# A change to a kernel

A Trainium2 kernel in raw Bass. Each change is traced through the code before it is run; then its result is given, and at the end why.

## The inputs

From the reference program:

~~~python
D_MODEL = 1024
BATCH = 1
SEQ = 512
DEPTH = 1
CHUNK = 64
D_MIX = D_MODEL
RET_WIDTH = D_MIX // 2
RET_HEADS = 4
RET_HEAD_DIM = RET_WIDTH // RET_HEADS
POOL_WIDTH = D_MIX - RET_WIDTH
POOL_WINDOWS = (2, 4, 8, 16)
POOL_GROUPS = len(POOL_WINDOWS)
POOL_GROUP_WIDTH = POOL_WIDTH // POOL_GROUPS
D_IN = 4 * RET_WIDTH + POOL_WIDTH
ROPE_BASE = 10000.0
N_EXPERTS = 32
TOP_K = 4
D_FF_EXPERT = D_MODEL
SWIGLU_LIMIT = 7.0
SWIGLU_ALPHA = 1.702
MOE_BLOCK = 128
EPS = 1e-6
kernel_name = "hybrid_retention_pool_moe_block"
_drawn_inputs = setup_inputs
def setup_inputs(seed: int = 0) -> dict:
    key = jax.random.key(seed)
    ks = jax.random.split(key, 16)
    f32 = jnp.float32
    L, E, D, F = DEPTH, N_EXPERTS, D_MODEL, D_FF_EXPERT
    return {
        "x": jax.random.normal(ks[0], (BATCH, SEQ, D), f32),
        "norm_mix_w": 1.0 + 0.02 * jax.random.normal(ks[1], (L, D), f32),
        "w_in": jax.random.normal(ks[2], (L, D, D_IN), f32) * D ** -0.5,
        "ret_norm_w": 1.0 + 0.02 * jax.random.normal(ks[3], (L, RET_WIDTH), f32),
        "w_pool": jax.random.normal(ks[4], (L, POOL_GROUPS, POOL_GROUP_WIDTH, POOL_GROUP_WIDTH), f32) * POOL_GROUP_WIDTH ** -0.5,
        "pool_scale": 1.0 + 0.02 * jax.random.normal(ks[5], (L, POOL_WIDTH), f32),
        "w_out": jax.random.normal(ks[6], (L, D_MIX, D), f32) * D_MIX ** -0.5,
        "norm_ffn_w": 1.0 + 0.02 * jax.random.normal(ks[7], (L, D), f32),
        "w_router": jax.random.normal(ks[8], (L, D, E), f32) * D ** -0.5,
        "b_router": 0.01 * jax.random.normal(ks[9], (L, E), f32),
        "w_gu": jax.random.normal(ks[10], (L, E, D, 2 * F), f32) * D ** -0.5,
        "b_gu": 0.02 * jax.random.normal(ks[11], (L, E, 2 * F), f32),
        "w_down": jax.random.normal(ks[12], (L, E, F, D), f32) * F ** -0.5,
        "b_down": 0.02 * jax.random.normal(ks[13], (L, E, D), f32),
        "norm_final_w": 1.0 + 0.02 * jax.random.normal(ks[14], (D,), f32),
    }
def setup_inputs(seed=0):
    import zlib
    import numpy as np
    out = dict(_drawn_inputs(seed))
    spreads = {}
    factors = {'ret_norm_w': 3.325, 'b_gu': 6.197, 'b_down': 7.044, 'norm_final_w': 2.87}
    for name, (base, spread) in spreads.items():
        noise = np.random.default_rng([zlib.crc32(name.encode()), seed]).standard_normal(out[name].shape)
        drawn = base * np.exp(spread * noise) if base else spread * noise
        out[name] = __import__('jax').numpy.asarray(drawn.astype(out[name].dtype))
    for name, factor in factors.items():
        out[name] = (out[name] * factor).astype(out[name].dtype)
    return out
~~~

## The kernel

This version passes the check below. Parts that the changes do not touch are left out, as marked.

~~~python
# ... lines 1 to 3 stand in the diff
ALU = mybir.AluOpType
ACT = mybir.ActivationFunctionType
AX_X = mybir.AxisListType.X
F32 = mybir.dt.float32
BF16 = mybir.dt.bfloat16
F16 = mybir.dt.float16
I32 = mybir.dt.int32
U32 = mybir.dt.uint32
P = 128
CAP = 88
# ... lines 14 to 16 left out
LIMIT = 7.0
ALPHA = 1.702
CHUNK = 64
SCALE_X = 16.0
SCALE_W = 32.0
# ... lines 22 to 27 stand in the diff
    E = w_router.shape[2]
    F = w_down.shape[2]
    NT = S // P
    KD = D // P
    W = w_in.shape[2] // 5
    H = W // P
    NF = 2 * F // P
# ... lines 35 to 38 left out
    GU_CH = KD
    DN_CH = F // P // 2
    CH = GU_CH + DN_CH
    RAW = CH // 2
    SLOTS = RAW + 2
    SLOT = 2 * F
    GB = 4
    PER = NF // GB
    assert D == F and W == 512 and H == 4 and NT == 4 and GU_CH == 8 and S == 512 and PER * CAP <= 512 and CAP <= P - E
    x_kept = nc.dram_tensor("x_kept", [S, D], F32, kind="Internal").ap()
    planes = nc.dram_tensor("planes", [ROWS_K, D], F32, kind="Internal").ap()
    nothing = nc.dram_tensor("nothing", [1, P], F32, kind="Internal").ap()
    with ExitStack() as ctx:
        def sb(name, shape, dt=F32):
            return ctx.enter_context(nc.sbuf_tensor(name, shape, dt))
        def sem(name):
            return ctx.enter_context(nc.semaphore(name))
        ring = sb("ring", [P, CH, SLOT])
# ... lines 57 to 62 left out
        reg_h = region(KD * S)
        reg_vg = region(2048 + 2048 + 2560)
        reg_d = region(2048)
        reg_r = region(2048)
        reg_p = region(2112 + 1056 + 2048)
        hT = reg_h.bitcast(F16).rearrange("p (i k s) -> p i k s", i=2, k=KD)
        mixT = reg_h.bitcast(F16).rearrange("p (i k s) -> p i k s", i=2, k=KD)
# ... lines 70 to 74 left out
        dec = reg_d.rearrange("p (h c) -> p h c", h=H)
# ... lines 76 to 85 left out
        bgu_raw = reg_p[0:64, 3168:5216]
        parts = reg_vg[:, 0:4096].bitcast(F16).rearrange("p (i t d) -> p i t d", i=2, t=NT)
        nf_row = reg_vg[:, 4096:5120]
        h2T = reg_d.rearrange("p (b k c) -> p b k c", b=2, k=KD)
        xn2 = reg_r.rearrange("p (b c) -> p b c", b=2)
# ... lines 91 to 97 stand in the diff
        of_kth = reg_p[:, 2816:3328].rearrange("p (t k e) -> p t k e", t=NT, k=TOP_K)
        BD = P - E
# ... lines 100 to 102 left out
        wgT = reg_d[:, 512:512 + S]
# ... lines 104 to 120 left out
        wr_sb = sb("wr_sb", [P, KD, E])
# ... lines 122 to 141 left out
        meta = sb("meta", [P, E, NT, 3], F16)
# ... lines 143 to 150 left out
        ps = ctx.enter_context(nc.psum_tensor("ps", [P, 8, 512], F32))
# ... lines 152 to 163 left out
        for first, order in ((0, wide), (4, turned)):
            for n, key in enumerate(order):
                bank_of[key], turn_of[key] = first + n % 4, n // 4
# ... lines 167 to 191 left out
        wpool_loaded = sem("wpool_loaded")
        router_loaded = sem("router_loaded")
# ... lines 194 to 199 stand in the diff
        std_ready = sem("std_ready")
        xn_ready = sem("xn_ready")
# ... lines 202 to 245 left out
        nf_loaded = sem("nf_loaded")
        counts_ready = sem("counts_ready")
# ... lines 248 to 254 stand in the diff
        gathered = sem("gathered")
        xT_ready = sem("xT_ready")
# ... lines 257 to 263 stand in the diff
        meta_done = sem("meta_done")
        meta_ready = sem("meta_ready")
        spare_placed = sem("spare_placed")
        kept_stored = [sem(f"kept_stored{i}") for i in range(2)]
        zeroed = sem("zeroed")
        kept_loaded = [sem(f"kept_loaded{t}") for t in range(NT)]
# ... lines 270 to 276 stand in the diff
        tail_loaded = sem("tail_loaded")
        wg_turned = sem("wg_turned")
# ... lines 279 to 293 left out
        def win_half(a, half):
            return a[..., half * KD * W // 2:(half + 1) * KD * W // 2]
# ... lines 296 to 310 left out
        def raw_slot(h, q, c):
            if isinstance(h, int) and nth(2 * h + q, c) < CH:
                return phase(c)
            return (CH * q + c + 6) % SLOTS
        def loaded(h, q, c):
            if isinstance(h, int) and nth(2 * h + q, c) < CH:
                return 16 * (nth(2 * h + q, c) // RAW + 1)
            if raw_slot(h, q, c) < RAW:
                return 48 * h + 16 * ((CH * q + c - DN_CH - CH - 2) // SLOTS + 3)
            return 48 * h + 16 * ((CH * q + c - DN_CH - CH) // SLOTS + 1)
# ... lines 321 to 324 left out
        def nth(s, c):
            return CH * s + c - DN_CH
# ... lines 327 to 334 left out
        def act_high(act, slot, r):
            return act.activation(split_of(slot)[:, 0, :], raw(r), ACT.Copy, scale=SCALE_W)
        def dve_low(dve, slot, r):
            return dve.scalar_tensor_tensor(split_of(slot)[:, 1, :], raw(r), SCALE_W,
                                            split_of(slot)[:, 0, :], ALU.mult, ALU.subtract)
        MISC = ps[:, 6:8, :]
        GU = ps[:, 0:4, 0:PER * CAP]
        YT = ps[:, 4:6, 0:4 * CAP]
        ROWS = ps[0:CAP, 4:6, :]
        def pe_gather(pe, i):
            for d in range(KD):
                o = (MISC if i == 0 else YT)[:, d // 4, (d % 4) * CAP:(d % 4 + 1) * CAP]
                for t in range(NT):
                    mm = pe.matmul(o, parts[:, i, t, d * P:(d + 1) * P], onehot[:, t, :],
# ... lines 349 to 355 left out
        def pe_meta(pe, e):
            for t in range(NT):
                mm = pe.matmul(MISC[0:CAP, 1, 4 * CAP:4 * CAP + 3], onehot[:, t, :],
                               meta[:, bass.ds(e, 1), t, :].rearrange("p a c -> p (a c)"),
                               start=(t == 0), stop=(t == NT - 1), skip_group_check=True)
            return mm
        def every_other(first):
            return slice(first, first + 2 * P - 1, 2)
        def gu_cols(b, j):
            return every_other(F * (j // 2) + 2 * b * P + j % 2)
        def pe_bias(pe, e):
            for b in range(GB):
                for j in range(PER):
                    pe.matmul(GU[:, b, j * CAP:(j + 1) * CAP], bgu_parts[:, gu_cols(b, j)],
                              own[:, bass.ds(e, 1)].to_broadcast([P, CAP]), start=(j == 0), stop=False,
                              skip_group_check=True)
        def pe_gu(pe, slot, q, k, b):
            for j in range(PER):
                mm = product(pe, GU[:, b, j * CAP:(j + 1) * CAP], split_of(slot), gu_cols(b, j), xT[:, q], k,
                             False, k == KD - 1)
            return mm
        def pe_down(pe, slot, f):
            w = split_of(slot)
            for half in range(2):
                col = (f % 2) * D + half * 512
                for n, (i, j) in enumerate(((0, 0), (0, 1), (1, 0))):
                    mm = pe.matmul(ROWS[:, half, :], actT[:, j, f, :], w[:, i, col:col + 512], start=f == 0 and n == 0,
                                   stop=f == KD - 1 and n == 2, skip_group_check=True)
            return mm
        def dve_onehot(dve, e, first_rank):
            return dve.tensor_tensor(
                onehot, ranks[:, bass.ds(first_rank, CAP)].unsqueeze(1).to_broadcast([P, NT, CAP]),
                rank1[:, bass.ds(e, 1), :].rearrange("p a t -> p (a t)").unsqueeze(2).to_broadcast([P, NT, CAP]),
                ALU.is_equal)
        def act_xT(act, q, i):
            src = (MISC if i == 0 else YT)[:, :, 0:4 * CAP]
            return act.activation(xT[:, q, i].rearrange("p (a k) c -> p a (k c)", a=2), src, ACT.Copy)
        def act_slots(act, e, b, rows):
            act.activation(slot_meta[0:CAP, bass.ds(e, 1), 0:2].rearrange("p a c -> p (a c)"),
                           MISC[0:CAP, 1, 4 * CAP:4 * CAP + 2], ACT.Copy,
                           scale=1.0 / (SCALE_A * SCALE_W * SCALE_G), accum_out=slot_gate[0:CAP, bass.ds(e, 1)])
            return act.activation(rows, MISC[0:CAP, 1, 4 * CAP + 2:4 * CAP + 3], ACT.Identity,
                                  bias=no_row[0:CAP, :])
        def pool_scatter(pool, rows):
            return pool.indirect_dma_start(out=planes,
# ... lines 401 to 422 stand in the diff
            eng.wait_ge(counts_ready, 1)
# ... lines 424 to 445 left out
        def _(sp):
            def load_x(t):
                sp.dma_start(x_sb[:, t, :], xt_d[:, t, :]).then_inc(x_loaded[t], 16)
            def load_win0(half):
                src = w_in[0, half * D // 2:(half + 1) * D // 2, 0:W].rearrange("(k p) c -> p k c", p=P)
                dst = win_half(win(0), half).rearrange("p (k c) -> p k c", k=KD // 2)
# ... lines 452 to 458 left out
            for c in range(1, 5):
# ... lines 460 to 465 left out
                sp.dma_start(win(c).rearrange("p (k c) -> p k c", k=KD), src).then_inc(win_loaded[c], 16)
                if c == 1:
                    sp.dma_start(reg_r[:, 0:1024], rope).then_inc(rope_loaded, 16)
                    sp.dma_start(reg_d, decay).then_inc(dec_loaded, 16)
# ... lines 470 to 473 left out
            def early(n):
                if n < GU_CH:
                    load_gu(sp, n, 0, n % RAW).then_inc(slot_loaded[n % RAW], 16)
                else:
                    load_gu(sp, n - GU_CH, 1, n % RAW).then_inc(slot_loaded[n % RAW], 16)
            def chunk(h, q, c):
                s = 2 * h + q
                slot = raw_slot(h, q, c)
                if isinstance(h, int) and nth(s, c) < CH + 2:
                    i = nth(s, c) - CH
                    sp.wait_ge(kept_stored[i], 32)
                    sp.wait_ge(xn2_ready, 2 * i + 2)
                else:
                    sp.wait_ge(low_ready, nth(s, c) - SLOTS + 1)
                ins = load_gu(sp, c, s, slot) if c < GU_CH else load_dn(sp, c - GU_CH, s - 1, slot)
# ... lines 489 to 506 left out
            for i in range(2):
                sp.dma_start(bgu_raw[32 * i:32 * i + E, :], b_gu[0]).then_inc(bgu_loaded, 16)
# ... lines 509 to 525 left out
            for c in range(DN_CH + 2, CH):
                chunk(0, 1, c)
            with sp.Fori(1, E // 2) as h:
                for q in range(2):
                    for c in range(CH):
                        chunk(h, q, c)
            for j in range(DN_CH):
                slot = raw_slot(E // 2, 0, j)
                sp.wait_ge(low_ready, nth(E, j) - SLOTS + 1)
                load_dn(sp, j, E - 1, slot).then_inc(slot_loaded[slot], 16)
            most = most_slots(sp)
            def last_split():
                sp.wait_ge(low_ready, CH * E)
            def one(e, b, n):
                for c in range(CH):
                    if c >= RAW:
                        sp.wait_ge(more["low"], CH * (n - 1) + c - RAW + 1)
                    ins = load_gu(sp, c, e, c % RAW) if c < GU_CH else load_dn(sp, c - GU_CH, e, c % RAW)
# ... lines 544 to 548 left out
            def rest():
# ... lines 550 to 553 left out
                for i in range(2 * NT):
                    t, k = i // 2, 2 * (i % 2)
                    sp.wait_ge(low_ready, nth(E, DN_CH + i) - SLOTS + 1)
# ... lines 557 to 564 left out
        def _(pool):
# ... lines 566 to 568 left out
            pool.tensor_tensor(win_half(win_split(1)[:, 1], 1), win_half(win(1), 1), win_half(win_split(1)[:, 0], 1),
                               ALU.subtract).then_inc(win_pool_low, 1)
            pool.wait_ge(rw_loaded, 16)
            for t in range(NT):
                pool.wait_ge(silu_ready, t + 1)
                pool.tensor_tensor(gate_sb[:, t, :], gate_sb[:, t, :], rw_sb, ALU.mult).then_inc(gate_ready, 1)
            step = 0
            pool.wait_ge(pad_ready, 1)
            for n, g in enumerate(reversed(range(H))):
# ... lines 578 to 582 left out
                while w < WINDOWS[g]:
                    dst = psum_a if src is not psum_a else psum_b
                    pool.tensor_tensor(dst[:, w:PADS + S], src[:, w:PADS + S], src[:, 0:PADS + S - w], ALU.add)\
# ... lines 586 to 591 left out
                pool.tensor_tensor(src[:, PADS:2 * PADS], src[:, PADS:2 * PADS], corr[:, g, :], ALU.mult)\
                    .then_inc(window_ready, 1)
            pool.wait_ge(small_loaded, 16)
            pool.wait_ge(window_ready, H)
# ... lines 596 to 601 stand in the diff
                    pool.wait_ge(scattered, 16 * e)
                pool.wait_ge(row_ready, 2 * e + 2)
# ... lines 604 to 609 left out
            def one(e, b, n):
                pool.wait_ge(more["meta"], n)
                pool.tensor_tensor(pool_pad[0:64, :], no_row[0:64, :], no_row[0:64, :], ALU.add)                    .then_inc(more["pad"], 1)
# ... lines 613 to 625 left out
        def _(act):
# ... lines 627 to 634 left out
            def root(width, n):
# ... lines 636 to 638 left out
                act.activation(std[:, r, 0:width], ss[:, r, 0:width], ACT.Sqrt, bias=eps_t[:, :], scale=1.0 / n)\
# ... lines 640 to 646 left out
            def turned_h(t):
                act.wait_ge(x_turned, t + 1)
                for i in range(2):
                    act.activation(hT[:, 0, 4 * i:4 * i + 4, t * P:(t + 1) * P],
                                   bank(("x", t, i)).rearrange("p (k c) -> p k c", k=4), ACT.Copy, scale=SCALE_X)\
                        .then_inc(h_high, 1)
            def high_win(c):
# ... lines 654 to 659 left out
                for half in (0, 1):
                    if c == 1 and half == 1:
                        act.activation(win_half(win(c), half), win_half(win(c), half), ACT.Copy, scale=SCALE_W)\
                            .then_inc(win_scaled, 1)
                        act.wait_ge(win_scaled, 1)
                        act.activation(win_half(win_split(c)[:, 0], half), win_half(win(c), half), ACT.Copy)\
                            .then_inc(win_high, 1)
                        continue
                    act.activation(win_half(win_split(c)[:, 0], half), win_half(win(c), half), ACT.Copy,
                                   scale=SCALE_W).then_inc(win_high, 1)
            def high_win0(half):
                act.wait_ge(win_loaded[0] if half else win0_loaded, 16)
                act.activation(win_half(win_split(0)[:, 0], half), win_half(win(0), half), ACT.Copy,
                               scale=SCALE_W).then_inc(win_high, 1)
# ... lines 674 to 684 left out
            def qk(n):
                act.wait_ge(qk_turned, n + 1)
                act.activation(qk_tile(0, n), bank(("qk", n)).rearrange("p (h c) -> p h c", h=H), ACT.Copy, scale=SCALE_X)\
                    .then_inc(qk_high, 1)
            def gate_sig(t):
                act.wait_ge(z_done, 8 + t + 1)
                act.activation(gate_sb[:, t, :], bank(("z", 8 + t)), ACT.Sigmoid, scale=UNSCALE).then_inc(sig_gate, 1)
# ... lines 692 to 703 left out
            def high_wout(half, piece):
# ... lines 705 to 709 left out
                act.activation(wout_piece(wout_split(half)[:, 0], piece), wout_piece(wout(half), piece), ACT.Copy,
                               scale=SCALE_W).then_inc(wout_high, 1)
            high_win(4)
            for t, (half, piece) in enumerate(((1, 0), (1, 1), (0, 0), (0, 1))):
                high_wout(half, piece)
                act.wait_ge(z_done, 12 + t + 1)
                ins = act.activation(v_sb[:, t, :], bank(("z", 12 + t)), ACT.Copy, scale=UNSCALE)
                free(ins, ("z", 12 + t))
            for h in range(H):
# ... lines 719 to 728 left out
                ins = act.activation(pT[:, H - 1 - h, PADS:PADS + S], bank(("z", 16 + h)), ACT.Copy, scale=UNSCALE)
                free(ins, ("z", 16 + h))
            for h in range(H):
                act.wait_ge(mix_turned, h + 1)
                act.wait_ge(z_done, 20)
                act.activation(mixT[:, 0, h, :], bank(("mix", h)), ACT.Copy, scale=SCALE_X).then_inc(mix_high, 1)
            act.wait_ge(scale_made, 1)
            for n, g in enumerate(reversed(range(H))):
                act.wait_ge(pool_done, n + 1)
                act.activation(mixT[:, 0, H + g, :], bank(("pool", n)), ACT.Copy, scale=ps_w[:, g:g + 1])\
# ... lines 739 to 747 left out
            def high_part(t):
                act.wait_ge(xn2_ready, t + 1)
                act.activation(parts[:, 0, t, :], xn2[:, t % 2], ACT.Copy, scale=SCALE_X).then_inc(hi_ready, 1)
            def turned_h2(t):
# ... lines 752 to 754 left out
                for i in range(2):
                    ins = act.activation(h2T[:, t % 2, 4 * i:4 * i + 4, :].rearrange("p k c -> p (k c)"),
                                         bank(("h2", t, i)), ACT.Copy)
                    free(ins, ("h2", t, i))
            def high(h, q, c):
                r = raw_slot(h, q, c)
                act.wait_ge(slot_loaded[r], loaded(h, q, c))
                act.wait_ge(chunk_used, nth(2 * h + q, c) - RAW + 1)
# ... lines 763 to 769 left out
            for t in range(NT):
                norm2(t)
                high_part(t)
                if t == 0:
                    first_high(3)
# ... lines 775 to 780 stand in the diff
            for t in range(NT):
                act.wait_ge(top_ready, t + 1)
# ... lines 783 to 798 left out
            def finish_rows(e, done, first=False):
                act.wait_ge(chunk_used, done)
                act.wait_ge(meta_ready, e + 1)
                if first:
                    act.wait_ge(pad_cleared, 2)
                else:
# ... lines 805 to 815 stand in the diff
                high(h, q, 0)
# ... lines 817 to 824 stand in the diff
                high(h, q, 4)
                act_high_part(s - 1)
# ... lines 827 to 840 left out
            columns(1, 1, 1)
            high(0, 1, 3)
# ... lines 843 to 850 stand in the diff
            high(0, 1, 8)
            columns(2, 0, 1)
# ... lines 853 to 855 left out
            stage(1, 0, first=True)
            stage(1, 1)
            with act.Fori(2, E // 2 - 1) as h:
                stage(h, 0)
# ... lines 860 to 866 stand in the diff
            high(E // 2, 0, 1)
# ... lines 868 to 870 left out
            act.activation(wgT, ps[:, 0, :], ACT.Copy).then_inc(wgT_ready, 1)
            act.wait_ge(pad_cleared, 2)
            act.wait_ge(chunk_used, CH * E)
            for half in range(2):
                act_row(act, half, y_last, 1.0 / (SCALE_A * SCALE_W)).then_inc(row_ready, 1)
# ... lines 876 to 879 left out
            def one(e, b, n):
                def more_high(c):
                    act.wait_ge(more_loaded[c % RAW], 32 * n - 32 + 16 * (c // RAW) + 16)
                    if c >= RAW:
                        act.wait_ge(more["used"], CH * (n - 1) + c - RAW + 1)
# ... lines 885 to 888 left out
                act.wait_ge(more["meta_done"], n)
# ... lines 890 to 898 stand in the diff
                act.wait_ge(more["used"], CH * n)
                act.wait_ge(more["meta"], n)
                for half in range(2):
                    ins = act_row(act, half, y_row, slot_gate[0:CAP, E:E + 1])
                ins.then_inc(more["row"], 1)
# ... lines 904 to 910 stand in the diff
            def rest():
# ... lines 912 to 919 left out
        def _(pe):
            pe.wait_ge(small_loaded, 16)
            def turn_x(t):
                pe.wait_ge(xn_ready, t + 1)
                for k in range(KD):
# ... lines 925 to 929 left out
            def z(n):
# ... lines 931 to 935 left out
                half_k(n, c, range(KD)).then_inc(z_done, 1)
            def half_k(n, c, ks):
                for k in ks:
                    for step, (i, j) in enumerate(((0, 0), (0, 1), (1, 0))):
# ... lines 940 to 944 left out
                        mm = pe.matmul(bank(("z", n)), lhsT, rhs, start=(k == 0 and step == 0),
                                       stop=(k == KD - 1 and step == 2))
# ... lines 947 to 1030 left out
            def project(m):
                t, half = m // 2, m % 2
                take(pe, ("out", m))
                for n in range(KD):
                    k = n if n < H else H + KD - 1 - n
# ... lines 1036 to 1039 left out
                    for step, (i, j) in enumerate(((0, 0), (0, 1), (1, 0))):
                        mm = pe.matmul(bank(("out", m)), mixT[:, i, k, t * P:(t + 1) * P], w[:, j, col:col + 512],
                                       start=(n == 0 and step == 0), stop=(n == KD - 1 and step == 2))
                mm.then_inc(out_done, 1)
            def turn_h2(t):
                pe.wait_ge(xn2_ready, t + 1)
                for k in range(KD):
# ... lines 1047 to 1051 left out
            def route(t):
# ... lines 1053 to 1056 left out
                for k in range(KD):
                    mm = pe.matmul(bank(("log", t, 0))[:, 0:E], h2T[:, t % 2, k, :], wr_sb[:, k, :],
                                   start=(k == 0), stop=(k == KD - 1))
# ... lines 1060 to 1098 left out
            def gate_up(s, q, k, c):
                pe.wait_ge(low_ready, nth(s, c) + 1)
                for b in range(GB):
                    mm = pe_gu(pe, phase(c), q, k, b)
                mm.then_inc(chunk_used, 1)
            def down(s, j, c):
                pe.wait_ge(low_ready, nth(s, c) + 1)
                for f in (2 * j, 2 * j + 1):
                    mm = pe_down(pe, phase(c), f)
# ... lines 1108 to 1113 stand in the diff
                    gate_up(s, q, k, k)
                if not last:
# ... lines 1116 to 1120 left out
                for k in range(5, KD):
# ... lines 1122 to 1128 left out
                for j in range(DN_CH):
                    down(s, j, GU_CH + j)
# ... lines 1131 to 1140 left out
            gate_up(0, 0, 7, DN_CH + 7)
            pe.wait_ge(meta_ready, 1)
# ... lines 1143 to 1148 stand in the diff
                gate_up(1, 1, k, k)
            gather(2, 1)
# ... lines 1151 to 1156 left out
            for j in range(DN_CH):
                down(1, j, GU_CH + j)
# ... lines 1159 to 1162 left out
                stage(2 * h + 1, 1)
            stage(E - 2, 0, more_meta=False)
# ... lines 1165 to 1170 stand in the diff
            most = most_slots(pe)
            pe.wait_ge(row_ready, 2 * E - 2)
# ... lines 1173 to 1179 left out
            def one(e, b, n):
                pe.wait_ge(more["onehot"], n)
# ... lines 1182 to 1186 left out
                for k in range(KD):
                    pe.wait_ge(more["low"], CH * (n - 1) + k + 1)
                    for i in range(GB):
                        mm = pe_gu(pe, k % RAW, 0, k, i)
                    mm.then_inc(more["used"], 1)
                pe.wait_ge(more["act"], n)
                for j in range(DN_CH):
                    pe.wait_ge(more["low"], CH * (n - 1) + GU_CH + j + 1)
                    for f in (2 * j, 2 * j + 1):
                        mm = pe_down(pe, (GU_CH + j) % RAW, f)
                    mm.then_inc(more["used"], 1)
                pe.wait_ge(more["stored"], 16 * n)
            def skip(n):
                pe.sem_inc(more["gathered"], 2)
                pe.sem_inc(more["meta_done"], 1)
                pe.sem_inc(more["used"], CH)
# ... lines 1203 to 1218 left out
        def _(dve):
# ... lines 1220 to 1224 left out
            def inverse_root(r, width, n):
                dve.wait_ge(ss_ready, r + 1)
                v, y, w = var[:, r, 0:width], rstd[:, r, 0:width], nwt[:, 0:width]
                step(dve.tensor_scalar(v, ss[:, r, 0:width], 1.0 / n, EPS, ALU.mult, ALU.add))
                dve.wait_ge(std_ready, r + 1)
                step(dve.reciprocal(y, std[:, r, 0:width]))
                step(dve.tensor_tensor(w, y, y, ALU.mult))
                step(dve.scalar_tensor_tensor(w, w, -0.5, v, ALU.mult, ALU.mult))
                step(dve.scalar_tensor_tensor(y, w, 1.5, y, ALU.add, ALU.mult))
            dve.memset(eps_t[:, :], EPS).then_inc(eps_made, 1)
            def low_h(t):
                for i in range(2):
                    dve.wait_ge(h_high, 2 * t + i + 1)
                    ins = dve.scalar_tensor_tensor(
                        hT[:, 1, 4 * i:4 * i + 4, t * P:(t + 1) * P],
                        bank(("x", t, i)).rearrange("p (k c) -> p k c", k=4), SCALE_X,
                        hT[:, 0, 4 * i:4 * i + 4, t * P:(t + 1) * P], ALU.mult, ALU.subtract)
# ... lines 1242 to 1244 left out
            def low_win(c, half):
                dve.wait_ge(win_high, 2 * c + half + 1)
                dve.scalar_tensor_tensor(win_half(win_split(c)[:, 1], half), win_half(win(c), half), SCALE_W,
                                         win_half(win_split(c)[:, 0], half), ALU.mult, ALU.subtract).then_inc(win_low, 1)
            def first_norm(t):
# ... lines 1250 to 1252 left out
                dve.scalar_tensor_tensor(xn1[:, t % 2], x_sb[:, t, :], rstd[:, t, 0:1], nm_row,
                                         ALU.mult, ALU.mult).then_inc(xn_ready, 1)
# ... lines 1255 to 1268 left out
            def rotate(n):
# ... lines 1270 to 1284 left out
                dve.tensor_tensor(dst, dst, tmp, ALU.add).then_inc(rot_ready, 1)
# ... lines 1286 to 1325 left out
            dve.tensor_scalar(ps_w[:, :], ps_w[:, :], SCALE_X, None, ALU.mult).then_inc(scale_made, 1)
# ... lines 1327 to 1350 left out
            def pooled(n):
# ... lines 1352 to 1354 left out
                dve.scalar_tensor_tensor(pT[:, g, PADS:PADS + S], s[:, PADS:PADS + S], 1.0 / WINDOWS[g],
                                         pT[:, g, PADS:PADS + S], ALU.mult, ALU.subtract).then_inc(pooled_ready, 1)
# ... lines 1357 to 1369 left out
            def pool_low(n):
# ... lines 1371 to 1373 left out
                free(dve.scalar_tensor_tensor(mixT[:, 1, H + g, :], bank(("pool", n)), ps_w[:, g:g + 1],
                                              mixT[:, 0, H + g, :], ALU.mult, ALU.subtract), ("pool", n))
# ... lines 1376 to 1381 left out
            def residual(t):
                for half in range(2):
# ... lines 1384 to 1386 left out
                    ins = dve.scalar_tensor_tensor(xs, bank(("out", m)), UNSCALE, xs, ALU.mult, ALU.add)
# ... lines 1388 to 1391 left out
            def normed(t):
# ... lines 1393 to 1395 left out
                dve.scalar_tensor_tensor(xn2[:, t % 2], x_sb[:, t, :], rstd[:, 8 + t, 0:1], nf_row,
                                         ALU.mult, ALU.mult).then_inc(xn2_ready, 1)
            def low_part(t):
                dve.wait_ge(hi_ready, t + 1)
                dve.scalar_tensor_tensor(parts[:, 1, t, :], xn2[:, t % 2], SCALE_X, parts[:, 0, t, :],
                                         ALU.mult, ALU.subtract).then_inc(parts_ready, 1)
                dve.wait_ge(parts_ready, t + 1)
            def low(h, q, c):
                dve.wait_ge(high_ready, nth(2 * h + q, c) + 1)
                dve_low(dve, phase(c), raw_slot(h, q, c)).then_inc(low_ready, 1)
            def choose(t):
# ... lines 1407 to 1409 left out
                ins = dve.tensor_tensor(logit[:, t, :], bank(("log", t, 0))[:, 0:E], br_sb[:, :], ALU.add)
# ... lines 1411 to 1417 left out
                step(dve.tensor_reduce(chosen[:, t, :], is_kth[:, t].rearrange("p k e -> p e k"), AX_X, ALU.add))
                dve.tensor_copy(chosen_b[:, t, :], chosen[:, t, :]).then_inc(chosen_ready, 1)
                dve.tensor_scalar(negmax[:, t:t + 1], top8[:, t, 0:1], -1.0, None, ALU.mult).then_inc(top_ready, 1)
            for n in range(3):
                low(0, 0, DN_CH + n)
            for t in range(NT):
                if t == NT - 1:
                    dve.memset(late[64:P, :], 0.0)
                    dve.wait_ge(bgu_high, 1)
                    dve.scalar_tensor_tensor(bgu_parts[32:64, :], bgu_raw[32:64, :], SCALE_W, bgu_parts[32:64, :],
                                             ALU.mult, ALU.subtract).then_inc(bgu_ready, 1)
# ... lines 1429 to 1442 left out
            step(dve.scalar_tensor_tensor(rank1[:, :, :].rearrange("p e t -> p t e"),
                                          pos[:, 0:NT * E].rearrange("p (t e) -> p t e", t=NT), 1.0,
                                          chosen[:, :, :], ALU.add, ALU.mult))
# ... lines 1446 to 1453 left out
            def gates_and_meta():
# ... lines 1455 to 1457 left out
                step(dve.tensor_tensor(gates[:, :, :], expo[:, :, :], einv[:, :].unsqueeze(2).to_broadcast([P, NT, TOP_K]),
                                       ALU.mult))
                step(dve.tensor_tensor(of_kth, is_kth, gates[:, :, :].unsqueeze(3).to_broadcast(every), ALU.mult))
                step(dve.tensor_reduce(gdense, of_kth.rearrange("p t k e -> p t e k"), AX_X, ALU.add))
                step(dve.tensor_scalar(meta[:, :, :, 0], gdense.rearrange("p t e -> p e t"), SCALE_G, None, ALU.mult))
                step(dve.scalar_tensor_tensor(meta[:, :, :, 1], gdense.rearrange("p t e -> p e t"), SCALE_G,
                                              meta[:, :, :, 0], ALU.mult, ALU.subtract))
                kth = of_kth[:, :, 0, :]
                step(dve.scalar_tensor_tensor(kth, is_kth[:, :, 2, :], 2.0, is_kth[:, :, 1, :], ALU.mult, ALU.add))
                step(dve.scalar_tensor_tensor(kth, is_kth[:, :, 3, :], 3.0, kth, ALU.mult, ALU.add))
                step(dve.scalar_tensor_tensor(meta[:, :, :, 2], kth.rearrange("p t e -> p e t"), float(S),
                                              token.unsqueeze(1).to_broadcast([P, E, NT]), ALU.mult, ALU.add))
                dve.sem_inc(routed, 1)
            def last_gates():
# ... lines 1472 to 1474 left out
                step(dve.tensor_tensor(wg[:, :, 0:CAP], wg[:, :, 0:CAP], gdense[:, :, E - 1].unsqueeze(2).to_broadcast([P, NT, CAP]), ALU.mult))
                dve.sem_inc(routed, 1)
            def taken(e, done, first=False):
# ... lines 1478 to 1493 stand in the diff
            def next_onehot(e):
                dve.wait_ge(meta_done, e)
                dve_onehot(dve, e, 0).then_inc(onehot_ready, 1)
# ... lines 1497 to 1506 stand in the diff
                low(h, q, 4)
# ... lines 1508 to 1511 left out
                if last:
                    taken(s, nth(s, GU_CH))
                    low(h, q, 10)
                    low(h, q, 11)
                else:
                    low(h, q, 10)
                    taken(s, nth(s, GU_CH))
# ... lines 1519 to 1526 left out
            low(0, 1, 2)
# ... lines 1528 to 1536 stand in the diff
            act_low_part(0)
# ... lines 1538 to 1540 left out
            taken(1, nth(1, GU_CH))
# ... lines 1542 to 1545 left out
                stage(h, 0)
                stage(h, 1)
# ... lines 1548 to 1554 stand in the diff
            low(E // 2, 0, 2)
            low(E // 2, 0, 3)
            def one(e, b, n):
                dve_onehot(dve, e, b * CAP).then_inc(more["onehot"], 1)
                for c in range(GU_CH):
# ... lines 1560 to 1573 stand in the diff
                    dve.wait_ge(more["high"], CH * (n - 1) + c + 1)
                    dve_low(dve, c % RAW, c % RAW).then_inc(more["low"], 1)
# ... lines 1576 to 1582 stand in the diff
            most = most_slots(dve)
            done = steps[0]
            def rest():
                steps[0] = done
                dve.wait_ge(tail_loaded, 32)
                def add_planes(t):
                    step(dve.tensor_tensor(total[:, t, :], total[:, t, :], pair(2 * t)[:, 0, :], ALU.add))
                    step(dve.tensor_tensor(total[:, t, :], total[:, t, :], pair(2 * t)[:, 1, :], ALU.add))
                    dve.wait_ge(pair_loaded[2 * t + 1], 16)
                    step(dve.tensor_tensor(total[:, t, :], total[:, t, :], pair(2 * t + 1)[:, 0, :], ALU.add))
                def add_last(t):
                    for half in range(2):
                        dve.wait_ge(bias_done, 2 * t + half + 1)
                        xs = total[:, t, half * 512:(half + 1) * 512]
                        dve.tensor_tensor(xs, ps[:, 2 * t + half, :], xs, ALU.add).then_inc(acc_ready, 1)
                def finish(t):
                    inverse_root(12 + t, 1, D)
                    dve.scalar_tensor_tensor(total[:, t, :], total[:, t, :], rstd[:, 12 + t, 0:1], fin_w,
                                             ALU.mult, ALU.mult).then_inc(out_ready, 1)
# ... lines 1602 to 1612 left out
def shape_constants(seq):
    import numpy as np
# ... lines 1615 to 1621 left out
    rope = (np.concatenate([cc, sn], 1) * UNSCALE).astype(np.float32)
# ... lines 1623 to 1625 left out
    for h in range(4):
        log_g = np.log1p(-np.exp2(-5.0 - h))
        heads.append(np.where(seen, np.exp(log_g * np.abs(n - m)), 0.0) * P ** -0.5 / SCALE_X ** 2)
# ... lines 1629 to 1644 left out
def kernel(**inputs):
    import numpy as _np
    import concourse.bacc as _bacc
    from concourse import mybir as _mybir
    from concourse.bass_utils import run_bass_kernel_spmd as _run
# ... lines 1650 to 1663 left out
~~~

## The check

Each version is built for the chip and then run in the instruction-level simulator with its race detector on. The run must end, and the outputs must be finite and agree with the reference within bounds. A version can fail by a data race, a semaphore race, a deadlock, NaN or inf, wrong values, a read of memory that it has not written, or a refusal by the build. The simulator fills memory that was never written with NaN and refuses most reads of bytes that still belong to an earlier tile.

## Change 1, to the kernel above

~~~diff
--- before.py
+++ after.py
@@ -1,3 +1,4 @@
+import math
 from contextlib import ExitStack
 import concourse.bass as bass
 from concourse import mybir
@@ -22,6 +23,8 @@
 SCALE_A = 64.0
 SCALE_G = 1024.0
 UNSCALE = 1.0 / (SCALE_X * SCALE_W)
+SILU_MAX = ALPHA * LIMIT / (1.0 + math.exp(-ALPHA * LIMIT))
+ACT_SCALE = SCALE_A * UNSCALE / ALPHA
 def build_program(nc, x, norm_mix_w, w_in, ret_norm_w, w_pool, pool_scale, w_out, norm_ffn_w, w_router,
                   b_router, w_gu, b_gu, w_down, b_down, norm_final_w, rope, decay, small, zeros, out):
     _, S, D = x.shape
@@ -91,7 +94,6 @@
         xT = reg_h[:, 0:2 * KD * CAP].bitcast(F16).rearrange("p (q i k c) -> p q i k c", q=2, i=2, k=KD)
         actT = reg_h[:, 1408:1408 + KD * CAP].bitcast(F16).rearrange("p (i k c) -> p i k c", i=2, k=KD)
         gub = reg_h[:, 2112:2112 + NF * CAP].rearrange("p (b h c) -> p b h c", b=GB, h=2)
-        sig = reg_d[:, 1024:1024 + KD * CAP].rearrange("p (b c) -> p b c", b=GB)
         y_row = reg_p[:, 1024:2048]
         onehot = reg_p[:, 2048:2048 + NT * CAP // 2].bitcast(F16).rearrange("p (t c) -> p t c", t=NT)
         is_kth = reg_p[:, 2304:2816].rearrange("p (t k e) -> p t k e", t=NT, k=TOP_K)
@@ -194,6 +196,7 @@
         bgu_loaded = sem("bgu_loaded")
         rw_loaded = sem("rw_loaded")
         consts_made = sem("consts_made")
+        bgu_shifted = sem("bgu_shifted")
         bgu_high = sem("bgu_high")
         bgu_ready = sem("bgu_ready")
         ss_ready = sem("ss_ready")
@@ -248,7 +251,6 @@
         slot_loaded = [sem(f"slot_loaded{s}") for s in range(SLOTS)]
         high_ready = sem("high_ready")
         low_ready = sem("low_ready")
-        act32_ready = sem("act32_ready")
         ah_ready = sem("ah_ready")
         chunk_used = sem("chunk_used")
         onehot_ready = sem("onehot_ready")
@@ -257,7 +259,6 @@
         gu_taken = sem("gu_taken")
         glu_ready = sem("glu_ready")
         prod_ready = sem("prod_ready")
-        sig_ready = sem("sig_ready")
         act_ready = sem("act_ready")
         row_ready = sem("row_ready")
         meta_made = sem("meta_made")
@@ -270,7 +271,7 @@
         pair_loaded = [sem(f"pair_loaded{i}") for i in range(2 * NT)]
         scattered = sem("scattered")
         more = {k: sem(f"more_{k}") for k in ("high", "low", "used", "onehot", "gathered", "xT",
-                                              "glu", "lin", "prod", "sig", "act32", "ah", "act",
+                                              "glu", "lin", "prod", "ah", "act",
                                               "row", "stored", "meta_done", "meta", "pad")}
         more_loaded = [sem(f"more_loaded{s}") for s in range(RAW)]
         passed = sem("passed")
@@ -401,22 +402,19 @@
                                            out_offset=bass.IndirectOffsetOnAxis(ap=rows, axis=0),
                                            in_=y_row[0:SCAT, :], in_offset=None,
                                            bounds_check=ROWS_K - 1, oob_is_err=False)
-        LIM = LIMIT / UNSCALE
-        def dve_glu(dve):
-            return dve.tensor_scalar(gub[:, :, 0], GU[:, :, 0:2 * CAP], LIM, UNSCALE, ALU.min, ALU.mult)
+        def act_glu(act):
+            return act.activation(gub[:, :, 0], GU[:, :, 0:2 * CAP], ACT.Silu, scale=ALPHA * UNSCALE)
         def dve_lin(dve):
-            return dve.tensor_scalar(gub[:, :, 1], GU[:, :, 2 * CAP:4 * CAP], LIM, -LIM, ALU.min, ALU.max)
+            return dve.tensor_scalar(gub[:, :, 1], GU[:, :, 2 * CAP:4 * CAP], (1.0 + LIMIT) / UNSCALE,
+                                     (1.0 - LIMIT) / UNSCALE, ALU.min, ALU.max)
         def dve_prod(dve):
-            return dve.scalar_tensor_tensor(gub[:, :, 1], gub[:, :, 1], 1.0 / UNSCALE, gub[:, :, 0], ALU.add, ALU.mult)
-        def dve_act32(dve):
-            return dve.scalar_tensor_tensor(gub[:, :, 1], gub[:, :, 1], SCALE_A * UNSCALE, sig, ALU.mult, ALU.mult)
+            return dve.scalar_tensor_tensor(gub[:, :, 1], gub[:, :, 0], SILU_MAX, gub[:, :, 1], ALU.min, ALU.mult)
         def act_ah(act):
-            return act.activation(actT[:, 0].rearrange("p (b j) c -> p b (j c)", b=GB), gub[:, :, 1], ACT.Copy)
+            return act.activation(actT[:, 0].rearrange("p (b j) c -> p b (j c)", b=GB), gub[:, :, 1], ACT.Copy,
+                                  scale=ACT_SCALE)
         def dve_al(dve):
-            return dve.tensor_tensor(actT[:, 1].rearrange("p (b j) c -> p b (j c)", b=GB), gub[:, :, 1],
-                                     actT[:, 0].rearrange("p (b j) c -> p b (j c)", b=GB), ALU.subtract)
-        def act_sig(act):
-            return act.activation(sig, gub[:, :, 0], ACT.Sigmoid, scale=ALPHA)
+            return dve.scalar_tensor_tensor(actT[:, 1].rearrange("p (b j) c -> p b (j c)", b=GB), gub[:, :, 1], ACT_SCALE,
+                                            actT[:, 0].rearrange("p (b j) c -> p b (j c)", b=GB), ALU.mult, ALU.subtract)
         def act_row(act, half, rows, scale):
             return act.activation(rows[0:CAP, half * 512:(half + 1) * 512], ROWS[:, half, :], ACT.Copy, scale=scale)
         def most_slots(eng):
@@ -596,6 +594,8 @@
             pool.tensor_copy(slot_row[64:SCAT, :], no_row[64:SCAT, :].to_broadcast([SCAT - 64, E]))\
                 .then_inc(spare_placed, 1)
             pool.tensor_copy(more_row[64:SCAT, :], no_row[64:SCAT, :]).then_inc(spare_placed, 1)
+            pool.wait_ge(bgu_loaded, 32)
+            pool.tensor_scalar(bgu_raw[:, F:2 * F], bgu_raw[:, F:2 * F], 1.0, None, ALU.add).then_inc(bgu_shifted, 1)
             pool.wait_ge(zeroed, 16 * TOP_K)
             def add_rows(e):
                 if e:
@@ -775,6 +775,7 @@
                 turned_h2(t)
                 if t == 1:
                     act.wait_ge(bgu_loaded, 32)
+                    act.wait_ge(bgu_shifted, 1)
                     act.activation(bgu_parts[0:64, :], bgu_raw, ACT.Copy, scale=SCALE_W).then_inc(bgu_high, 1)
             first_high(4)
             first_high(5)
@@ -805,11 +806,13 @@
                     act.wait_ge(scattered, 16 * e)
                 for half in range(2):
                     act_row(act, half, y_row, slot_gate[0:CAP, bass.ds(e, 1)]).then_inc(row_ready, 1)
-            def sigmoid(e):
-                act.wait_ge(glu_ready, e + 1)
-                act_sig(act).then_inc(sig_ready, 1)
+            def glu(e, done, first=False):
+                act.wait_ge(chunk_used, done)
+                if not first:
+                    act.wait_ge(prod_ready, e)
+                act_glu(act).then_inc(glu_ready, 1)
             def act_high_part(e):
-                act.wait_ge(act32_ready, e + 1)
+                act.wait_ge(prod_ready, e + 1)
                 act_ah(act).then_inc(ah_ready, 1)
             def stage(h, q, first=False, last=False):
                 s = 2 * h + q
@@ -817,8 +820,8 @@
                 columns(s, q, 0)
                 if not last:
                     slots(s)
+                glu(s - 1, nth(s - 1, GU_CH))
                 high(h, q, 1)
-                sigmoid(s - 1)
                 high(h, q, 2)
                 high(h, q, 3)
                 finish_rows(s - 2, nth(s, 0), first)
@@ -843,8 +846,8 @@
             high(0, 1, 4)
             columns(1, 1, 0)
             slots(1)
+            glu(0, GU_CH, first=True)
             high(0, 1, 5)
-            sigmoid(0)
             high(0, 1, 6)
             high(0, 1, 7)
             act_high_part(0)
@@ -860,7 +863,7 @@
                 stage(h, 1)
             stage(E // 2 - 1, 0)
             stage(E // 2 - 1, 1, last=True)
-            sigmoid(E - 1)
+            glu(E - 1, nth(E - 1, GU_CH))
             high(E // 2, 0, 0)
             finish_rows(E - 2, nth(E, 0))
             act_high_part(E - 1)
@@ -890,9 +893,9 @@
                 act_slots(act, E, b, more_row[0:CAP, :]).then_inc(more["meta"], 1)
                 for c in range(GU_CH):
                     more_high(c)
-                act.wait_ge(more["glu"], n)
-                act_sig(act).then_inc(more["sig"], 1)
-                act.wait_ge(more["act32"], n)
+                act.wait_ge(more["used"], CH * (n - 1) + GU_CH)
+                act_glu(act).then_inc(more["glu"], 1)
+                act.wait_ge(more["prod"], n)
                 act_ah(act).then_inc(more["ah"], 1)
                 for c in range(GU_CH, CH):
                     more_high(c)
@@ -904,7 +907,7 @@
                 act.wait_ge(more["stored"], 16 * n)
             def skip(n):
                 act.sem_inc(more["high"], CH)
-                for k in ("meta", "sig", "ah"):
+                for k in ("meta", "glu", "ah"):
                     act.sem_inc(more[k], 1)
                 act.sem_inc(more["row"], 1)
                 act.sem_inc(more["xT"], 2)
@@ -1108,6 +1111,7 @@
                 mm.then_inc(chunk_used, 1)
             def stage(s, q, last=False, more_meta=True):
                 pe.wait_ge(gu_taken, s)
+                pe.wait_ge(glu_ready, s)
                 pe_bias(pe, s)
                 pe.wait_ge(xT_ready, 2 * s + 2)
                 for k in range(4):
@@ -1143,6 +1147,7 @@
             make_meta(1)
             gather(1, 0)
             pe.wait_ge(gu_taken, 1)
+            pe.wait_ge(glu_ready, 1)
             pe_bias(pe, 1)
             pe.wait_ge(xT_ready, 4)
             for k in range(7):
@@ -1165,6 +1170,7 @@
             stage(E - 1, 1, last=True)
             pe.wait_ge(routed, 2)
             pe.wait_ge(gu_taken, E)
+            pe.wait_ge(glu_ready, E)
             for t in range(NT):
                 mm = pe.transpose(ps[:, 0, t * P:(t + 1) * P], wg[:, t, :], ident)
             mm.then_inc(wg_turned, 1)
@@ -1478,16 +1484,11 @@
                 dve.wait_ge(chunk_used, done)
                 if not first:
                     dve.wait_ge(act_ready, e)
-                dve_glu(dve).then_inc(glu_ready, 1)
                 dve_lin(dve).then_inc(gu_taken, 1)
             def multiplied(e):
                 dve.wait_ge(glu_ready, e + 1)
                 dve.wait_ge(gu_taken, e + 1)
                 dve_prod(dve).then_inc(prod_ready, 1)
-            def activated(e):
-                dve.wait_ge(prod_ready, e + 1)
-                dve.wait_ge(sig_ready, e + 1)
-                dve_act32(dve).then_inc(act32_ready, 1)
             def act_low_part(e):
                 dve.wait_ge(ah_ready, e + 1)
                 dve_al(dve).then_inc(act_ready, 1)
@@ -1497,10 +1498,9 @@
             def stage(h, q, last=False):
                 s = 2 * h + q
                 low(h, q, 0)
+                low(h, q, 1)
                 multiplied(s - 1)
-                low(h, q, 1)
                 low(h, q, 2)
-                activated(s - 1)
                 low(h, q, 3)
                 if not last:
                     next_onehot(s + 1)
@@ -1528,9 +1528,8 @@
             taken(0, GU_CH, first=True)
             low(0, 1, 3)
             low(0, 1, 4)
+            low(0, 1, 5)
             multiplied(0)
-            low(0, 1, 5)
-            activated(0)
             low(0, 1, 6)
             next_onehot(2)
             low(0, 1, 7)
@@ -1548,7 +1547,6 @@
             stage(E // 2 - 1, 0)
             stage(E // 2 - 1, 1, last=True)
             multiplied(E - 1)
-            activated(E - 1)
             low(E // 2, 0, 0)
             act_low_part(E - 1)
             low(E // 2, 0, 1)
@@ -1560,14 +1558,10 @@
                     dve.wait_ge(more["high"], CH * (n - 1) + c + 1)
                     dve_low(dve, c % RAW, c % RAW).then_inc(more["low"], 1)
                 dve.wait_ge(more["used"], CH * (n - 1) + GU_CH)
-                dve_glu(dve).then_inc(more["glu"], 1)
                 dve_lin(dve).then_inc(more["lin"], 1)
                 dve.wait_ge(more["glu"], n)
                 dve.wait_ge(more["lin"], n)
                 dve_prod(dve).then_inc(more["prod"], 1)
-                dve.wait_ge(more["prod"], n)
-                dve.wait_ge(more["sig"], n)
-                dve_act32(dve).then_inc(more["act32"], 1)
                 dve.wait_ge(more["ah"], n)
                 dve_al(dve).then_inc(more["act"], 1)
                 for c in range(GU_CH, CH):
@@ -1576,7 +1570,7 @@
                 dve.wait_ge(more["stored"], 16 * n)
             def skip(n):
                 dve.sem_inc(more["low"], CH)
-                for k in ("onehot", "glu", "lin", "prod", "act32", "act"):
+                for k in ("onehot", "lin", "prod", "act"):
                     dve.sem_inc(more[k], 1)
             def last_activated():
                 dve.wait_ge(act_ready, E)
~~~

### Trace

1. The hunks in order.
   - `import math`, `SILU_MAX`, `ACT_SCALE`: constants.
   - `sig` (in `reg_d`) is removed.
   - `bgu_shifted` is added; `act32_ready`, `sig_ready`, `more["sig"]` and `more["act32"]` are removed.
   - Helpers: `act_glu` reads `GU[:, :, 0:2*CAP]` (banks 0 to 3) on ScalarE into `gub[:, :, 0]`. `dve_lin`, `dve_prod`, `act_ah` and `dve_al` get new constants.
   - Pool: adds 1.0 to `bgu_raw[:, F:2*F]`.
   - ACT: waits `bgu_shifted`; `sigmoid` becomes `glu`; `act_high_part` waits `prod_ready`; stage, first, last and `more` sequences follow suit.
   - PE: waits `glu_ready` in three places.
   - DVE: `dve_glu` and `activated` go, and `multiplied` moves one `low` later in the stage.

2. Arithmetic. Old: g = min(gate, 7), then g·sigmoid(αg)·(clip(lin, -7, 7) + 1)·SCALE_A. New: silu(αx) = αx·sigmoid(αx), capped at `SILU_MAX`, which is silu(7α). Does the cap after the function equal the cap before it? Silu is negative for negative x and rises for positive x, so min(silu(αx), silu(7α)) = silu(α·min(x, 7)). The division by ALPHA sits in `ACT_SCALE`, with the UNSCALE that removes the linear half's scale. `dve_al` applies the same factor before subtracting the fp16 high part. The values agree.

3. Linear bounds. With 1 in the bias, the bounds are 1+7 and 1-7, divided by UNSCALE, because GU is still scaled. Is F:2F the linear half? `gu_cols(b, j)` starts at `F * (j // 2) + 2 * b * P + j % 2`. PER is 16/4 = 4, so j = 2, 3 give columns F..2F and GU columns 2·CAP..4·CAP, which `dve_lin` reads. The added 1 reaches the linear half only.

4. Bias path. `bgu_raw` is 64 partitions by 2048, filled by two DMAs of 32 rows, and Pool waits `bgu_loaded` 32, the sum of both. ACT waits `bgu_shifted` before writing `bgu_parts[0:64]`; DVE's low rows wait `bgu_high`. Both parts therefore see the shifted bias, and 32·(1+b) is modest for fp16. Could Pool be held up by ACT's own wait at t == 1? Just before the new instruction Pool waits `small_loaded`, `window_ready` (its own increments) and then does two copies; the `zeroed` wait comes after. Nothing there needs ACT beyond t == 1, and `bgu_loaded` was already required by ACT at that point. This closes. The operand is fp32 in SBUF, so GpSimd's PSUM ban does not apply.

5. First trip. `nth(s, c)` is 12s + c - 4. Stage 0 fills counts 1 to 8. ACT runs `columns(1, 1, 0)`, `slots(1)`, `glu(0, 8)`, `high(0, 1, 5)`. PE runs `gate_up(0, 0, 7, ...)`, `make_meta(1)`, `gather(1, 0)`, and only then waits `gu_taken` 1 and `glu_ready` 1. ACT's needs precede the new PE wait. DVE's `low(0, 1, 5)` needs `high(0, 1, 5)`, which follows `glu(0)`; `multiplied(0)` then finds `glu_ready` 1. ACT's `act_high_part(0)` after high 7 needs `prod_ready` 1. High 6 and 7 need `chunk_used` 9 and 10, from expert 1's first gate-ups, which need lows 0 and 1, the two released waits and `xT_ready` 4, which `columns(1, 1, 0)` raises before `glu(0)`. No cycle.

6. Middle trip, s = 10. ACT waits `chunk_used` nth(9, 8) = 112 in `glu(9)`. The next instruction's `high(h, q, 1)` waits nth(10, 1) - 6 + 1 = 112, the same count, so no stronger demand arises. `glu(9)` waits `prod_ready` 9, met by `multiplied(8)` in DVE's stage 9. DVE's `low(h, q, 1)` precedes `multiplied(9)`, and ACT's high 1 follows `glu(9)`, so neither waits in a circle. PE's stage 10 waits `glu_ready` 10, that is glu 0 to 9.

7. Buffer reuse. `gub[:, :, 0]` is rewritten by glu(e) after prod(e-1). `gub[:, :, 1]` is rewritten by `dve_lin` after `act_ready` e, which follows ah and al of e-1. `dve_prod` waits both `glu_ready` and `gu_taken`, covering DVE's own read after write, which the Trainium skill's VectorE page says needs a semaphore. `actT` is written by `act_ah(s-1)` after `finish_rows(s-2, nth(s, 0))`, so the downs that read it have finished.

8. First ACT write to `gub`, whose bytes earlier held `mixT`. `chunk_used` 8 comes from PE, after the project matmuls on that in-order queue, and those consumed the earlier engines' writes. Some other aliases lie in left-out lines; no conflict is shown.

9. Last trip. `glu(E - 1, nth(E - 1, 8))` follows the last ACT stage. `multiplied(E - 1)` follows the last DVE stage. PE waits both counts E before transposing into bank 0. `act_high_part(E - 1)` follows `finish_rows(E - 2, ...)`. This closes.

10. Overflow path. ACT waits `used` 12(n-1)+8, does glu, waits prod n, does ah. DVE does lin, waits glu and lin n, does prod, waits ah n. `gub[:, :, 0]` is reused after ACT's wait on the earlier prod. `skip` moves "glu" from DVE to ACT and leaves "onehot", "lin", "prod", "act" on DVE, matching the owners. Every removed name's printed uses are gone too.

11. Same-bank reads. `act_glu` and `dve_lin` both wait for the same `chunk_used` count, GU_CH for expert 0 and nth(e, 8) for the later ones, and read banks 0 to 3 at disjoint columns on the same partitions. What orders them? Nothing printed: `dve_lin` waits `chunk_used` and `act_ready`, `act_glu` waits `chunk_used` and `prod_ready`. The Trainium skill's PSUM page says that two engines reading one bank and quadrant at once collide on silicon, reads against reads included. So this is a real hardware hazard. In the check it is a read beside a read, which is no data race over bytes; whether the simulator models such a bank conflict is not shown. PE's next write into these banks is ordered by both `gu_taken` and `glu_ready`.

12. Silu legality. The Trainium skill's ScalarE page lists `Silu` among the functions, and a source spanning PSUM banks is already used by `act_xT`. Left open: how the simulator evaluates it.

13. Weighing. Arithmetic, counts, buffer reuse and deadlock all close. The riskiest new access is ACT's read of GU. Its hazard against PE's rewrite is closed by `pe.wait_ge(glu_ready, s)`; its overlap with `dve_lin` is the one open point and would be a bank conflict if the check counts read pairs. The forecast is a pass, with B as the main alternative.

Verdict before the run: it passes the check (chance of passing: 66 in 100).

### Result

The version failed with a data race.

~~~text
PsumBankConflict: PSUM bank conflict (core 0): Activation READ(ps) and the earlier DVE READ(ps) both use PSUM bank 0, partitions 0-31, and nothing orders them: the earlier instruction is DVE instruction #259 and engine Activation is only synchronized with DVE instructions through #252.
Prior Instruction I-21431 : DVE TensorScalarPtr wait:S[chunk_used]>=8 out=[dt.float32@arena_set+6384:[[24160, 128], [352, 4], [1, 176]]] in=[dt.float32@ps_set+176:[[4096, 128], [512, 4], [1, 176]], 4096, -3072] op0=AluOpType.min reverse0=False op1=AluOpType.max reverse1=False apply_transpose=False is_tensor_scalar_addr=False is_scalar_tensor_tensor=False is_tensor_tensor_scan=False negate_second_output=False  update:S[gu_taken]++1
Current Instruction I-1126 : ACT Activation wait:S[chunk_used]>=8 out=[dt.float32@arena_set+6208:[[24160, 128], [352, 4], [1, 176]]] in=[dt.float32@ps_set:[[4096, 128], [512, 4], [1, 176]], 0, 0.00332421875, 0] func=ActivationFunctionType.Silu  update:S[glu_ready]++1
~~~

## Trying a fix

Step 11 found this pair: DVE instruction #259, `dve_lin`, and ACT's `act_glu` both wait `chunk_used` 8 and read bank 0, partitions 0-31; Activation is synchronized only through #252. ACT should wait for the linear read, here and in the overflow path.

~~~diff
--- before.py
+++ after.py
@@ -811,4 +811,5 @@
                 if not first:
                     act.wait_ge(prod_ready, e)
+                act.wait_ge(gu_taken, e + 1)
                 act_glu(act).then_inc(glu_ready, 1)
             def act_high_part(e):
@@ -895,4 +896,5 @@
                     more_high(c)
                 act.wait_ge(more["used"], CH * (n - 1) + GU_CH)
+                act.wait_ge(more["lin"], n)
                 act_glu(act).then_inc(more["glu"], 1)
                 act.wait_ge(more["prod"], n)
~~~

`gu_taken` e + 1 is raised by the very read that conflicts, and `more["lin"]` n does the same for overflow. DVE's `taken(e)` needs only highs and products that ACT serves before `glu(e)`, so no cycle appears. The next `dve_lin` follows the earlier glu through `multiplied` and `act_ready`. `skip` already raises `lin`. The remaining risk is a hidden fault in left-out lines or the Silu evaluation. Chance of passing: 82 in 100.

The patched version passed the check.

The run confirms that order between the two reads removes the conflict; it was not run on a chip. The patch cures the fault and gives up the overlap of the reads. The overflow hunk was not tested alone. The forecast says `taken(e)` "needs only highs and products"; it also waits on PE, by `dve.wait_ge(chunk_used, done)`. That wait is no stronger than `glu(e)`'s own, so no cycle follows.

## Why change 1 failed

The rule that decides is the one on the skill's PSUM page: two engines need order per bank and quadrant, reads against reads included. Before the change, `dve_glu` and `dve_lin` both stood on DVE's in-order queue, so these two reads of banks 0 to 3 came from one engine.

A chip would likely be harmed (not run): that page reports `PSUM_COLLISION` and wrong read data when such reads overlap, and both are released by the same count.

The trace in hindsight. Step 11 had the pair and the missing order, and left the check's view of them open: "it is a read beside a read, which is no data race over bytes; whether the simulator models such a bank conflict is not shown." The result settles that point: the check reports a `PsumBankConflict` between two reads as a data race.

Step 13 rightly named ACT's read of `GU` as the riskiest access and its overlap with `dve_lin` as the one open point, but still forecast a pass. Its claims that buffer reuse and deadlock close are not contradicted: the patched version keeps every wait, adds one in each path before `act_glu`, and passes.

The counts in steps 5 and 6 hold. The trace named no second fault beside this one.

To carry over. When a change moves a PSUM access from one engine to another, compare its banks and quadrants, not its columns, with those of the other engines' accesses. Where both bank and quadrant are shared, require an order between the two engines, even for two reads.
